# Reordering the scalar and vector engine work between the output projection and the PLE gate matmuls

A Trainium2 kernel in raw Bass, reviewed for correctness before it was run.

## The reference

~~~python
import jax, jax.numpy as jnp
from jax import lax
import numpy as np
D_MODEL = 2048
BATCH = 1
SEQ = 256
DEPTH = 1
FOX_HEADS = 8
FOX_HEAD_DIM = 128
FOX_WIDTH = FOX_HEADS * FOX_HEAD_DIM
SWA_Q_HEADS = 16
SWA_KV_HEADS = 2
SWA_HEAD_DIM = 64
SWA_WIDTH = SWA_Q_HEADS * SWA_HEAD_DIM
SWA_KV_WIDTH = SWA_KV_HEADS * SWA_HEAD_DIM
WINDOW = 128
Q_BLOCK = 128
ROPE_THETA = 10000.0
PLE_DIM = 256
NORM_EPS = 1e-6
SPLIT_SIZES = (
    FOX_WIDTH,
    FOX_WIDTH,
    FOX_WIDTH,
    FOX_WIDTH,
    FOX_HEADS,
    SWA_WIDTH,
    SWA_KV_WIDTH,
    SWA_KV_WIDTH,
    SWA_WIDTH,
    D_MODEL,
    D_MODEL,
)
N_IN = sum(SPLIT_SIZES)
kernel_name = "fox_swa_sink_gated_hybrid"
def rms_norm(x, g):
    xf = x.astype(jnp.float32)
    y = xf * lax.rsqrt(jnp.mean(xf * xf, axis=-1, keepdims=True) + NORM_EPS)
    return (y * g.astype(jnp.float32)).astype(x.dtype)
def apply_rope(x, pos):
    half = x.shape[-1] // 2
    inv = ROPE_THETA ** (-jnp.arange(half, dtype=jnp.float32) / half)
    ang = pos.astype(jnp.float32)[..., None] * inv
    cos = jnp.cos(ang)[:, :, None, :]
    sin = jnp.sin(ang)[:, :, None, :]
    xf = x.astype(jnp.float32)
    x1, x2 = xf[..., :half], xf[..., half:]
    out = jnp.concatenate([x1 * cos - x2 * sin, x2 * cos + x1 * sin], axis=-1)
    return out.astype(x.dtype)
def forgetting_attention(q, k, v, log_f):
    B, S, H, D = q.shape
    nb = S // Q_BLOCK
    c = jnp.cumsum(log_f.astype(jnp.float32), axis=1)
    cT = c.transpose(0, 2, 1)
    qb = q.reshape(B, nb, Q_BLOCK, H, D).transpose(1, 0, 2, 3, 4)
    cb = cT.reshape(B, H, nb, Q_BLOCK).transpose(2, 0, 1, 3)
    kpos = jnp.arange(S)
    scale = D ** -0.5
    def one_block(args):
        i, q_i, c_i = args
        s = jnp.einsum('bqhd,bkhd->bhqk', q_i, k, preferred_element_type=jnp.float32) * scale
        s = s + c_i[..., :, None] - cT[..., None, :]
        qpos = i * Q_BLOCK + jnp.arange(Q_BLOCK)
        causal = kpos[None, :] <= qpos[:, None]
        s = jnp.where(causal, s, -jnp.inf)
        w = jax.nn.softmax(s, axis=-1)
        return jnp.einsum('bhqk,bkhd->bqhd', w.astype(v.dtype), v)
    out = lax.map(one_block, (jnp.arange(nb), qb, cb))
    return out.transpose(1, 0, 2, 3, 4).reshape(B, S, H, D)
def sliding_window_sink_attention(q, k, v, sinks):
    B, S, Hq, D = q.shape
    Hkv = k.shape[2]
    G = Hq // Hkv
    nb = S // WINDOW
    qb = q.reshape(B, nb, WINDOW, Hkv, G, D)
    kb = k.reshape(B, nb, WINDOW, Hkv, D)
    vb = v.reshape(B, nb, WINDOW, Hkv, D)
    pad = ((0, 0), (1, 0), (0, 0), (0, 0), (0, 0))
    kk = jnp.concatenate([jnp.pad(kb, pad)[:, :-1], kb], axis=2)
    vv = jnp.concatenate([jnp.pad(vb, pad)[:, :-1], vb], axis=2)
    s = jnp.einsum('bnqhgd,bnkhd->bnhgqk', qb, kk,
                   preferred_element_type=jnp.float32) * (D ** -0.5)
    qi = jnp.arange(WINDOW)[:, None] + WINDOW
    ki = jnp.arange(2 * WINDOW)[None, :]
    rel = qi - ki
    band = (rel >= 0) & (rel < WINDOW)
    has_prev = (jnp.arange(nb) > 0)[:, None, None] | (ki >= WINDOW)[None]
    mask = band[None] & has_prev
    s = jnp.where(mask[None, :, None, None], s, -jnp.inf)
    sink = sinks.astype(jnp.float32).reshape(Hkv, G)[None, None, :, :, None, None]
    m = jnp.maximum(jnp.max(s, axis=-1, keepdims=True), sink)
    e = jnp.exp(s - m)
    w = e / (jnp.sum(e, axis=-1, keepdims=True) + jnp.exp(sink - m))
    out = jnp.einsum('bnhgqk,bnkhd->bnqhgd', w.astype(v.dtype), vv)
    return out.reshape(B, S, Hq, D)
def setup_inputs(seed: int = 0) -> dict:
    key = jax.random.key(seed)
    ks = jax.random.split(key, 16)
    f32 = jnp.float32
    x = jax.random.normal(ks[0], (BATCH, SEQ, D_MODEL), f32)
    p = jax.random.normal(ks[1], (DEPTH, BATCH, SEQ, PLE_DIM), f32)
    offset = jax.random.randint(ks[2], (BATCH, 1), 0, 1024, dtype=jnp.int32)
    positions = (offset + jnp.arange(SEQ, dtype=jnp.int32)[None, :]).astype(jnp.int32)
    pre_norm_g = 1.0 + 0.05 * jax.random.normal(ks[3], (DEPTH, D_MODEL), f32)
    w_in = jax.random.normal(ks[4], (DEPTH, D_MODEL, N_IN), f32) * D_MODEL ** -0.5
    b_forget = jax.random.uniform(ks[5], (DEPTH, FOX_HEADS), f32, 1.0, 4.0)
    sinks = 0.5 * jax.random.normal(ks[6], (DEPTH, SWA_Q_HEADS), f32)
    w_o_fox = jax.random.normal(ks[7], (DEPTH, FOX_WIDTH, D_MODEL), f32) * FOX_WIDTH ** -0.5
    w_o_swa = jax.random.normal(ks[8], (DEPTH, SWA_WIDTH, D_MODEL), f32) * SWA_WIDTH ** -0.5
    w_out = jax.random.normal(ks[9], (DEPTH, D_MODEL, D_MODEL), f32) * D_MODEL ** -0.5
    post_norm_g = 1.0 + 0.05 * jax.random.normal(ks[10], (DEPTH, D_MODEL), f32)
    w_ple = jax.random.normal(ks[11], (DEPTH, PLE_DIM, D_MODEL), f32) * PLE_DIM ** -0.5
    w_ple_gate = jax.random.normal(ks[12], (DEPTH, D_MODEL, D_MODEL), f32) * D_MODEL ** -0.5
    return {"x": x, "p": p, "positions": positions, "pre_norm_g": pre_norm_g, "w_in": w_in,
            "b_forget": b_forget, "sinks": sinks, "w_o_fox": w_o_fox, "w_o_swa": w_o_swa,
            "w_out": w_out, "post_norm_g": post_norm_g, "w_ple": w_ple, "w_ple_gate": w_ple_gate}
def reference(x, p, positions, pre_norm_g, w_in, b_forget, sinks, w_o_fox, w_o_swa,
              w_out, post_norm_g, w_ple, w_ple_gate):
    B, S, _ = x.shape
    cuts = np.cumsum(SPLIT_SIZES)[:-1].tolist()
    for i in range(DEPTH):
        h = rms_norm(x, pre_norm_g[i])
        proj = jnp.einsum('bsd,dn->bsn', h, w_in[i])
        (q_a, k_a, v_a, z_a, f_a, q_b, k_b, v_b, z_b, g_a, g_b) = jnp.split(proj, cuts, axis=-1)
        log_f = jax.nn.log_sigmoid(f_a.astype(jnp.float32) + b_forget[i].astype(jnp.float32))
        y_a = forgetting_attention(q_a.reshape(B, S, FOX_HEADS, FOX_HEAD_DIM),
                                   k_a.reshape(B, S, FOX_HEADS, FOX_HEAD_DIM),
                                   v_a.reshape(B, S, FOX_HEADS, FOX_HEAD_DIM), log_f)
        y_a = y_a.reshape(B, S, FOX_WIDTH) * jax.nn.silu(z_a)
        y_a = jnp.einsum('bsc,cd->bsd', y_a, w_o_fox[i])
        qr = apply_rope(q_b.reshape(B, S, SWA_Q_HEADS, SWA_HEAD_DIM), positions)
        kr = apply_rope(k_b.reshape(B, S, SWA_KV_HEADS, SWA_HEAD_DIM), positions)
        y_b = sliding_window_sink_attention(qr, kr, v_b.reshape(B, S, SWA_KV_HEADS, SWA_HEAD_DIM),
                                            sinks[i])
        y_b = y_b.reshape(B, S, SWA_WIDTH) * jax.nn.silu(z_b)
        y_b = jnp.einsum('bsc,cd->bsd', y_b, w_o_swa[i])
        merged = jax.nn.sigmoid(g_a) * y_a + jax.nn.sigmoid(g_b) * y_b
        out = jnp.einsum('bsd,de->bse', merged, w_out[i])
        x = x + rms_norm(out, post_norm_g[i])
        e = jnp.einsum('bsp,pd->bsd', p[i].astype(x.dtype), w_ple[i])
        gate = jax.nn.sigmoid(jnp.einsum('bsd,de->bse', x, w_ple_gate[i]))
        x = x + gate * e
    return x
_drawn_inputs = setup_inputs
def setup_inputs(seed=0):
    import zlib
    import numpy as np
    out = dict(_drawn_inputs(seed))
    spreads = {}
    factors = {'sinks': 6.554}
    for name, (base, spread) in spreads.items():
        noise = np.random.default_rng([zlib.crc32(name.encode()), seed]).standard_normal(out[name].shape)
        drawn = base * np.exp(spread * noise) if base else spread * noise
        out[name] = __import__('jax').numpy.asarray(drawn.astype(out[name].dtype))
    for name, factor in factors.items():
        out[name] = (out[name] * factor).astype(out[name].dtype)
    return out
~~~

## The kernel before

This version passed the check below.

Parts that the change does not touch are left out, as marked.

~~~python
from contextlib import ExitStack
import numpy as np
import concourse.bass as bass
from concourse import mybir
F32 = mybir.dt.float32
F32R = mybir.dt.float32r
I32 = mybir.dt.int32
ACT = mybir.ActivationFunctionType
ALU = mybir.AluOpType
AX = mybir.AxisListType
P = 128
D_MODEL, SEQ = 2048, 256
FOX_HEADS, FOX_DIM = 8, 128
FOX_WIDTH = FOX_HEADS * FOX_DIM
SWA_HEADS, SWA_KV, SWA_DIM = 16, 2, 64
SWA_WIDTH = SWA_HEADS * SWA_DIM
KV_WIDTH = SWA_KV * SWA_DIM
GROUP = SWA_HEADS // SWA_KV
PLE_DIM = 256
EPS = 1e-6
ROPE_THETA = 10000.0
HALF = SWA_DIM // 2
MASKED = -1e30
NT = SEQ // P
KT = D_MODEL // P
N = 512
UK = 2
RING = 4
NC = D_MODEL // N
UPC = KT // UK
UPO = FOX_WIDTH // P // UK
_SIZES = (FOX_WIDTH,) * 4 + (FOX_HEADS, SWA_WIDTH, KV_WIDTH, KV_WIDTH, SWA_WIDTH, D_MODEL, D_MODEL)
C_QA, C_KA, C_VA, C_ZA, C_F, C_QB, C_KB, C_VB, C_ZB, C_GA, C_GB = np.cumsum((0,) + _SIZES[:-1]).tolist()
KVF = 2 * KV_WIDTH + FOX_HEADS
CHUNKS = [("kvf", 0, C_KB), ("qb", 0, C_QB), ("qb", 1, C_QB + N), ("zb", 0, C_ZB), ("zb", 1, C_ZB + N)]
# ... lines 36 to 38 left out
NCH = len(CHUNKS)
U_MIX = NCH * UPC
MIX_UNITS = 2 * UPC + 2 * UPO
E0, E1 = 1, NC - 1
U_E0 = U_MIX + NC * MIX_UNITS
U_OUT = U_E0 + E0
U_E1 = U_OUT + NC * UPC
U_GATE = U_E1 + E1
U_END = U_GATE + NC * UPC
LAST_PIECES = ((0, slice(0, N)), (1, slice(0, N // 2)), (1, slice(N // 2, N)))
G_MIX = NCH
G_E0 = G_MIX + 4 * NC
G_OUT = G_E0 + E0
G_E1 = G_OUT + NC
E1_SIDE = 1
G_GATE = G_E1 + E1 - 1
def e1_group(n):
    return G_E1 + n - (n > E1_SIDE)
HEADS = SWA_HEADS + FOX_HEADS
SCORES_AT = [5 * UPC + 2 * h for h in range(SWA_HEADS)] + [72, 76, 80, 84, 101, 103, 105, 107]
HEAD_AT = {u: h for h, u in enumerate(SCORES_AT)}
KVF_OUT = UPC + 3
DECAY_AT = KVF_OUT + 5
BIAS_AT = DECAY_AT + 8
T_USES = [(17, "kbT", 0), (22, "qbT", 0), (23, "qbT", 1), (30, "qbT", 2), (31, "qbT", 3), (33, "pT", 0),
# ... lines 64 to 69 left out
T_INDEX = {use[1:]: i for i, use in enumerate(T_USES)}
T_AT = {}
for _u in T_USES:
    T_AT.setdefault(_u[0], []).append(_u[1:])
T_MIX = len(T_USES)
T_XN = T_MIX + 2 * NC
# ... lines 76 to 78 left out
ROUND = 12582912.0
PI_BELOW = 3.1415925
def build(nc, x, p, positions, pre_norm_g, w_in, b_forget, sinks, w_o_fox, w_o_swa, w_out, post_norm_g,
          w_ple, w_ple_gate, inv_freq, out):
    ctx = ExitStack()
    def sb(name, shape, dt=F32, stack=ctx):
        return stack.enter_context(nc.sbuf_tensor(name, shape, dt))
    def sem(name):
        return ctx.enter_context(nc.semaphore(name))
    with ctx:
# ... lines 89 to 146 left out
        acc = [ctx.enter_context(nc.psum_tensor(f"acc{i}", [P, NT, N], F32)) for i in range(2)]
        tp = [ctx.enter_context(nc.psum_tensor(f"tp{i}", [P, N], F32)) for i in range(2)]
        sc = ctx.enter_context(nc.psum_tensor("sc", [P, N], F32))
        ov = ctx.enter_context(nc.psum_tensor("ov", [P, N], F32))
# ... lines 151 to 185 left out
        decay_dram = nc.dram_tensor("decay_dram", (FOX_HEADS, 3 * P), F32, kind="Internal").ap()
# ... lines 187 to 194 left out
        def width(u):
            return KVF if isinstance(u, int) and u < UPC else N
        def t_bank(i):
            return tp[i % 2]
        def left(eng, g):
            eng.wait_ge(acc_out[g % 2], g // 2 + 1)
        def t_left(eng, i):
            eng.wait_ge(t_out[i % 2], i // 2 + 1)
# ... lines 203 to 205 left out
        def _(sp):
# ... lines 207 to 234 left out
            with sp.Fori(0, NC) as i:
                u = i * UPC + U_OUT
                for j in range(UPC):
                    load(u + j, (U_OUT + j) % RING, out_w, UK * j, bass.ds(i * N, N))
                    if j == UPC - 2:
                        sp.dma_start(x_res[:, :, bass.ds(i * N, N)], x_v[:, :, bass.ds(i * N, N)]).then_inc(late_loaded[0], 16)
                        sp.dma_start(g2_sb[:, bass.ds(i * N, N)],
                                     post_norm_g[0, bass.ds(i * N, N)].partition_broadcast(P)).then_inc(late_loaded[1], 16)
            for n in range(E1):
                load(U_E1 + n, (U_E1 + n) % RING, ple_w, 0, slice((E0 + n) * N, (E0 + n + 1) * N))
# ... lines 245 to 249 left out
            for i, (t, cols) in enumerate(LAST_PIECES):
                sp.wait_ge(result_ready, n + i + 1)
                sp.dma_start(out_v[:, t, n * N + cols.start:n * N + cols.stop], sg[:, n % 2, t, cols]).then_inc(stored[n % 2], 16)
            sp.wait_ge(stored[0], 16 * (NC // 2))
            sp.wait_ge(stored[1], 16 * (NC // 2 - 1 + len(LAST_PIECES)))
        @block.gpsimd
        def _(pool):
# ... lines 257 to 285 left out
            for c in range(3):
# ... lines 287 to 292 left out
                if c:
                    pool.wait_ge(t_done, T_INDEX[("kbT", 0) if c == 1 else ("qbT", 1)] + 1)
                src = raw[:, :, 0:w].rearrange("p t (h a d) -> p t h a d", a=2, d=HALF)
                tmp = rtmp[:, :, 0:w].rearrange("p t (h a d) -> p t h a d", a=2, d=HALF)
# ... lines 297 to 310 left out
                if c:
                    pool.tensor_tensor(rot[:, :, :], rtmp[:, :, :], rot[:, :, :], ALU.add).then_inc(rope_done, 1)
                else:
                    for kv in range(SWA_KV):
# ... lines 315 to 319 left out
                    r_.then_inc(rope_done, 1)
            pool.wait_ge(ms2_step, 2)
            pool.tensor_tensor(rms2[:, 2, :], rms2[:, 0, :], rms2[:, 1, :], ALU.pow).then_inc(pow2_ready, 1)
        @block.scalar
        def _(act):
# ... lines 325 to 327 left out
            act.activation(rms[:, 1, :], half[:, :], ACT.Copy, scale=-1.0)
            act.activation(rms2[:, 1, :], half[:, :], ACT.Copy, scale=-1.0).then_inc(exponents_ready, 1)
            def w_high(u, slot, turn_):
                act.wait_ge(w_loaded[slot], turn_ * 16 + 16)
                if not isinstance(u, int) or u >= RING:
                    act.wait_ge(unit_done, u - RING + 1)
                w = N
                if width(u) == KVF:
                    w = 2 * KV_WIDTH
                    act.wait_ge(f_loaded, 16)
                    act.activation(w_hi[:, slot, :, w:KVF], w_f[:, UK * u:UK * (u + 1), :], ACT.Copy)
                act.activation(w_hi[:, slot, :, 0:w], w_st[:, slot, :, 0:w], ACT.Copy).then_inc(hi_ready, 1)
            def x_high(j):
                act.wait_ge(xT_done, j + 1)
# ... lines 342 to 345 left out
            def evacuate(c):
                what, g, _ = CHUNKS[c]
                a = acc[c % 2]
                act.wait_ge(unit_done, UPC * (c + 1))
                if what == "kvf":
                    act.wait_ge(r_ready, 1)
# ... lines 352 to 357 left out
                elif what in ("qb", "qa", "ka"):
# ... lines 359 to 365 left out
                    for t in range(NT):
                        r_ = act.activation(raw[:, t, :], a[:, t, :], ACT.Copy, scale=rms[:, which, t:t + 1])
                    r_.then_inc(acc_out[c % 2], 1)
                elif what == "va":
                    for t in range(NT):
                        r_ = act.activation(va[:, t, g * N:(g + 1) * N], a[:, t, :], ACT.Copy, scale=rms[:, 2, t:t + 1])
                    r_.then_inc(acc_out[c % 2], 1)
                else:
                    dst = szb if what == "zb" else sza
# ... lines 375 to 387 left out
            def copy_out(what, n):
                i = T_INDEX[(what, n)]
                act.wait_ge(t_done, i + 1)
                src = t_bank(i)
                if what == "probs":
                    if n >= 2:
                        act.wait_ge(pv_done, n - 1)
                    act.activation(probsT[:, n % 2, :], src[:, 0:3 * P], ACT.Copy).then_inc(t_out[i % 2], 1)
                elif what in ("y", "pT"):
                    w = 2 * SEQ if what == "pT" else SEQ
                    dst = pT_hi[:, :, :] if what == "pT" else yT_hi[:, n:n + 1, :]
                    act.activation(dst, src[:, 0:w].rearrange("p (k s) -> p k s", s=SEQ), ACT.Copy).then_inc(hi_part, 1)
                else:
                    dst = {"kbT": kbT, "qbT": qbT, "qaT": qaT, "kaT": kaT}[what]
                    scale = SWA_DIM ** -0.5 if what == "qbT" else 1.0
                    act.activation(dst[:, 2 * n:2 * n + 2, :], src[:, :].rearrange("p (k s) -> p k s", s=SEQ),
                                   ACT.Copy, scale=scale).then_inc(t_out[i % 2], 1)
            def after(u):
                if u == UPC - 1:
                    act.wait_ge(angle_ready, 1)
                    act.activation(trig[:, 0:2, :, :], ang[:, :, :, :], ACT.Sin).then_inc(trig_ready, 1)
                if u in (UPC, UPC + 1):
                    t = u - UPC
                    for x_part in x_loaded:
                        act.wait_ge(x_part, 16)
                    act.activation((sza, szb)[t][:, :, :], x_in[:, t, :].rearrange("p (a n) -> p a n", a=NT), ACT.Square,
                                   accum_out=sumsq[:, t:t + 1]).then_inc(sumsq_ready, 1)
                if u == KVF_OUT or u % UPC == UPC - 1 and UPC < u < U_MIX:
                    evacuate(0 if u == KVF_OUT else u // UPC)
                if u == KVF_OUT + 1:
# ... lines 418 to 422 left out
                if u == DECAY_AT:
                    act.wait_ge(decay_done, 1)
                    act.activation(decay_rows, sc[0:FOX_HEADS, 0:3 * P], ACT.Copy).then_inc(decay_copied, 1)
                if u == DECAY_AT + 1:
                    act.wait_ge(decay_copied, 1)
# ... lines 428 to 435 left out
            def gate_tanh(slot_g):
                for t in range(NT):
                    r_ = act.activation(sg[:, slot_g, t, :], acc[(G_MIX + slot_g) % 2][:, t, :], ACT.Tanh,
                                        scale=rms[:, 3, t:t + 1])
                r_.then_inc(acc_out[(G_MIX + slot_g) % 2], 1)
            def merged_high(i, s):
                n = T_MIX + s
                act.wait_ge(t_done, i * 2 + (n + 1))
                act.activation(mT_hi[:, bass.ds(i * 4 + 2 * s, 2), :] if not isinstance(i, int) else mT_hi[:, 4 * i + 2 * s:4 * i + 2 * s + 2, :],
                               t_bank(n)[:, :].rearrange("p (k s) -> p k s", s=SEQ), ACT.Copy, scale=0.5).then_inc(hi_part, 1)
            def mix(i):
                u = i * MIX_UNITS + U_MIX
                turn_ = i * (MIX_UNITS // RING) + (U_MIX // RING)
                for j in range(MIX_UNITS):
                    w_high(u + (j + RING), j % RING, turn_ + (j // RING + 1))
                    if isinstance(i, int):
                        after(u + j)
                    if not isinstance(i, int) and j == 1:
                        for s in range(2):
                            merged_high(i - 1, s)
                    if j in (UPC - 1, 2 * UPC - 1):
                        which = j // UPC
                        act.wait_ge(unit_done, u + (j + 1))
                        gate_tanh(which)
            for u in range(RING):
                if u == 0:
                    act.wait_ge(g1_loaded, 16)
                if u < 2:
                    x_high(u)
                w_high(u, u, 0)
            for u in range(U_MIX):
                if u < UPC - 2:
                    x_high(u + 2)
                w_high(u + RING, u % RING, u // RING + 1)
                after(u)
            mix(0)
            with act.Fori(1, NC) as i:
                mix(i)
            def last_tanh(n):
                g = G_GATE + n
                act.wait_ge(unit_done, U_GATE + UPC * (n + 1))
                if n >= 2:
                    act.wait_ge(stored[n % 2], 16 * (n // 2))
                act.activation(sg[:, n % 2, :, :], acc[g % 2][:, :, :], ACT.Tanh, scale=0.5).then_inc(acc_out[g % 2], 1)
            def last_tanh_pieces():
                n = NC - 1
                act.wait_ge(stored[n % 2], 16 * (n // 2))
                for i, (t, cols) in enumerate(LAST_PIECES):
                    act.wait_ge(piece_done, i + 1)
                    act.activation(sg[:, n % 2, t, cols], last_bank[i], ACT.Tanh,
                                   scale=0.5).then_inc(piece_tanh, 1)
            for u in range(U_E0, U_END):
                if u + RING < U_END:
                    w_high(u + RING, u % RING, u // RING + 1)
                if u < U_OUT or U_E1 <= u < U_GATE:
                    n = u - U_E0 if u < U_OUT else E0 + u - U_E1
                    g = G_E0 + n if n < E0 else e1_group(n - E0)
                    act.wait_ge(unit_done, u + 1)
                    if n == E0 + E1_SIDE:
                        for t, bank in enumerate((sc, ov)):
                            r_ = act.activation(ple[:, t, n * N:(n + 1) * N], bank[:, :], ACT.Copy, scale=0.5)
                        r_.then_inc(side_out, 1)
                    else:
                        act.activation(ple[:, :, n * N:(n + 1) * N], acc[g % 2][:, :, :], ACT.Copy, scale=0.5).then_inc(acc_out[g % 2], 1)
                if u == U_OUT - 1:
                    for s in range(2):
                        merged_high(NC - 1, s)
                if U_OUT <= u < U_E1 and (u - U_OUT) % UPC == UPC - 1:
                    n = (u - U_OUT) // UPC
                    act.wait_ge(unit_done, u + 1)
                    for t in range(NT):
                        act.activation(sg[:, 0, t, :], acc[(G_OUT + n) % 2][:, t, :], ACT.Square,
                                       accum_out=sumsq2[:, n, t:t + 1]).then_inc(sq_ready, 1)
                if U_GATE - 2 <= u < U_GATE + UPC - 2:
                    j = u - U_GATE + 2
                    i = T_XN + j
                    act.wait_ge(t_done, i + 1)
                    act.activation(hT_hi[:, 2 * j:2 * j + 2, :], t_bank(i)[:, :].rearrange("p (k s) -> p k s", s=SEQ),
                                   ACT.Copy).then_inc(hi_part, 1)
                if u >= U_GATE and (u - U_GATE) % UPC == UPC - 1 and u < U_END - 1:
                    last_tanh((u - U_GATE) // UPC)
                if u >= U_GATE + UPC and (u - U_GATE) % UPC == 1:
                    n = (u - U_GATE) // UPC - 1
                    act.wait_ge(result_ready, n + 1)
                    act.dma_start(out_v[:, :, n * N:(n + 1) * N], sg[:, n % 2, :, :]).then_inc(stored[n % 2], 16)
            last_tanh_pieces()
        @block.vector
        def _(dve):
            dve.memset(half[:, :], 0.5).then_inc(half_ready, 1)
            def angles():
                dve.wait_ge(pos_loaded, 32)
                dve.tensor_copy(pos_f[:, :], pos_i[:, :]).then_inc(angle_step, 1)
                dve.wait_ge(angle_step, 1)
                for t in range(NT):
                    for a in range(2):
                        r_ = dve.tensor_scalar(ang[:, a, t, :], inv_sb[:, :], pos_f[:, t:t + 1], None, ALU.mult)
                r_.then_inc(angle_step, 1)
                dve.wait_ge(angle_step, 2)
                for a in range(2):
                    r_ = dve.tensor_scalar(turn[:, a, :, :], ang[:, a, :, :], 1.0 / (2.0 * np.pi), 0.25 * a,
                                           ALU.mult, ALU.add)
                r_.then_inc(angle_step, 1)
                dve.wait_ge(angle_step, 3)
                dve.tensor_scalar(turn[:, :, :, :], turn[:, :, :, :], ROUND, -ROUND, ALU.add, ALU.add).then_inc(angle_step, 1)
                for n, part in enumerate((TWO_PI_1, TWO_PI_2, TWO_PI_3)):
                    dve.wait_ge(angle_step, 4 + n)
                    dve.scalar_tensor_tensor(out=ang[:, :, :, :], in0=turn[:, :, :, :], scalar=-part, in1=ang[:, :, :, :],
                                             op0=ALU.mult, op1=ALU.add).then_inc(angle_step, 1)
                dve.wait_ge(angle_step, 7)
                dve.tensor_scalar(ang[:, 1, :, :], ang[:, 1, :, :], 0.5 * np.pi, None, ALU.add).then_inc(angle_step, 1)
                dve.wait_ge(angle_step, 8)
                dve.tensor_scalar(ang[:, :, :, :], ang[:, :, :, :], PI_BELOW, -PI_BELOW, ALU.min, ALU.max).then_inc(angle_ready, 1)
            def w_low(u, slot):
                dve.wait_ge(hi_ready, u + 1)
                w = N
                if width(u) == KVF:
                    w = 2 * KV_WIDTH
                    dve.tensor_tensor(w_lo[:, slot, :, w:KVF], w_f[:, UK * u:UK * (u + 1), :],
                                      w_hi[:, slot, :, w:KVF].bitcast(F32), ALU.subtract)
                dve.tensor_tensor(w_lo[:, slot, :, 0:w], w_st[:, slot, :, 0:w], w_hi[:, slot, :, 0:w].bitcast(F32),
                                  ALU.subtract).then_inc(lo_ready, 1)
            def x_low(j):
                dve.wait_ge(hT_hi_ready, j + 1)
                for k in range(2):
                    kk = 2 * j + k
                    r_ = dve.scalar_tensor_tensor(out=hT_lo[:, kk, :], in0=four[j % 4][:, k * SEQ:(k + 1) * SEQ],
                                                  scalar=g1T[:, kk:kk + 1], in1=hT_hi[:, kk, :].bitcast(F32),
                                                  op0=ALU.mult, op1=ALU.subtract)
                r_.then_inc(hT_ready, 1)
            def split_low(dst_lo, dst_hi, n_hi, i, scale=1.0):
                dve.wait_ge(hi_part, n_hi)
                w = dst_hi.shape[1] * SEQ
                dve.scalar_tensor_tensor(out=dst_lo, in0=t_bank(i)[:, 0:w].rearrange("p (k s) -> p k s", s=SEQ), scalar=scale,
                                         in1=dst_hi.bitcast(F32), op0=ALU.mult, op1=ALU.subtract).then_inc(t_out[i % 2], 1)
            def silu(c):
                what, g, _ = CHUNKS[c]
                n = [i for i, x_ in enumerate(CHUNKS) if x_[0] in ("zb", "za")].index(c)
                v = (szb if what == "zb" else sza)[:, :, g * N:(g + 1) * N]
                dve.wait_ge(z_tanh, n + 1)
                dve.scalar_tensor_tensor(out=v, in0=v, scalar=1.0, in1=acc[c % 2][:, :, :], op0=ALU.add,
                                         op1=ALU.mult).then_inc(acc_out[c % 2], 1)
            def softmax_max(h):
                dve.wait_ge(scores_done, h + 1)
                if h >= 2:
                    dve.wait_ge(t_done, T_INDEX[("probs", h - 2)] + 1)
                b = mask[:, 1, :] if h < SWA_HEADS else bias[:, h - SWA_HEADS, :]
                for t, cols in ((0, slice(0, P)), (1, slice(P, 3 * P))):
                    r_ = dve.tensor_tensor_reduce(probs[:, h % 2, cols], sc[:, cols], b[:, cols], 1.0, -3e38, ALU.add,
                                                  ALU.max, row[:, 0, h, t:t + 1])
                r_.then_inc(row_max, 1)
                dve.wait_ge(row_max, h + 1)
                if h < SWA_HEADS:
                    dve.tensor_scalar(row[:, 1, h, :], row[:, 0, h, :], sink_sb[:, h:h + 1], -1.0, ALU.max,
                                      ALU.mult).then_inc(neg_max, 1)
                else:
                    dve.tensor_scalar(row[:, 1, h, :], row[:, 0, h, :], -1.0, None, ALU.mult).then_inc(neg_max, 1)
            def denominators(h):
                dve.wait_ge(exp_done, h + 1)
                which = 2
                if h < SWA_HEADS:
                    dve.tensor_tensor(row[:, 4, h, :], row[:, 2, h, :], row[:, 3, h, :], ALU.add).then_inc(den_ready, 1)
                    dve.wait_ge(den_ready, h + 1)
                    which = 4
                dve.reciprocal(row[:, 5, h, :], row[:, which, h, :]).then_inc(rec_ready, 1)
                dve.wait_ge(rec_ready, h + 1)
                dve.tensor_tensor(row[:, 5, h, :], row[:, 5, h, :], rms[:, 3, :], ALU.mult).then_inc(inv_ready, 1)
            def gated_values(h):
                fox = h >= SWA_HEADS
# ... lines 604 to 610 left out
                if q >= 2 and off == 0:
                    dve.wait_ge(t_done, T_INDEX[("y", q - 2)] + 1)
                z = sza if fox else szb
                for t in range(NT):
# ... lines 615 to 619 left out
            def after(u):
                if u == UPC - 2:
                    angles()
                if u == UPC:
                    dve.wait_ge(trig_ready, 1)
                    dve.tensor_scalar(trig[:, 2, :, :], trig[:, 0, :, :], -1.0, None, ALU.mult).then_inc(nsin_ready, 1)
                if u == UPC + 1:
                    dve.wait_ge(sumsq_ready, 2)
                    dve.tensor_scalar(rms[:, 0, :], sumsq[:, :], 1.0 / D_MODEL, EPS, ALU.mult, ALU.add).then_inc(ms_ready, 1)
                if u == UPC + 2:
                    dve.wait_ge(pow_ready, 1)
                    dve.tensor_scalar(rms[:, 3, :], rms[:, 2, :], 0.5, None, ALU.mult)
                    dve.tensor_scalar(rms[:, 4, :], rms[:, 2, :], FOX_DIM ** -0.5, None, ALU.mult).then_inc(r_ready, 1)
                if u == KVF_OUT:
                    left(dve, 0)
                    dve.wait_ge(small_loaded, 32)
                    for t in range(NT):
                        r_ = dve.tensor_tensor(fg[:, 0, t, :], fg[:, 0, t, :], bf_sb[:, :], ALU.add)
                    r_.then_inc(f_step, 1)
                    dve.wait_ge(f_step, 1)
                    dve.tensor_scalar(fg[:, 1, :, :], fg[:, 0, :, :], -1.0, None, ALU.mult).then_inc(f_step, 1)
                    dve.wait_ge(f_step, 2)
                    dve.tensor_tensor(fg[:, 1, :, :], fg[:, 0, :, :], fg[:, 1, :, :], ALU.max).then_inc(f_step, 1)
                    dve.tensor_scalar(log_f[:, :, :], fg[:, 0, :, :], 0.0, None, ALU.min).then_inc(f_step, 1)
                if u == KVF_OUT + 1:
                    dve.wait_ge(f_exp, 1)
                    dve.tensor_scalar(fg[:, 2, :, :], fg[:, 2, :, :], 1.0, None, ALU.add).then_inc(f_one, 1)
                if u == KVF_OUT + 3:
                    dve.wait_ge(f_ln, 1)
                    dve.wait_ge(f_step, 4)
                    dve.tensor_tensor(log_f[:, :, :], log_f[:, :, :], fg[:, 3, :, :], ALU.subtract).then_inc(log_f_ready, 1)
                if u == BIAS_AT:
                    dve.wait_ge(decay_spread, 16)
                    dve.wait_ge(masks_ready, 7)
                    dve.tensor_tensor(bias[:, :, :], bias[:, :, :], mask[:, 0:1, :].to_broadcast([P, FOX_HEADS, 3 * P]),
                                      ALU.add).then_inc(bias_ready, 1)
                if u in HEAD_AT:
                    softmax_max(HEAD_AT[u])
# ... lines 658 to 661 left out
                for what, n in T_AT.get(u, ()):
                    if what in ("y", "pT"):
                        i = T_INDEX[(what, n)]
                        hi, lo = (pT_hi[:, :, :], pT_lo[:, :, :]) if what == "pT" else (yT_hi[:, n:n + 1, :], yT_lo[:, n:n + 1, :])
                        split_low(lo, hi, splits.index((what, n)) + 1, i)
                if u % UPC == UPC - 1 and u < U_MIX and CHUNKS[u // UPC][0] in ("zb", "za"):
                    silu(u // UPC)
            def merged_low(i, s):
# ... lines 670 to 672 left out
                else:
                    lo, hi = (m[:, bass.ds(i * 4 + 2 * s, 2), :] for m in (mT_lo, mT_hi))
                split_low(lo, hi, i * 2 + (len(splits) + s + 1), n, 0.5)
            def mix(i):
                u = i * MIX_UNITS + U_MIX
                for j in range(MIX_UNITS):
                    for g, last in ((1, 2 * UPC + UPO - 1), (0, MIX_UNITS - 1)):
                        if j == last:
                            n = (G_MIX + g) // 2 + 1
                            dve.wait_ge(unit_done, u + (j + 1))
                            dve.wait_ge(acc_out[(G_MIX + g) % 2], i * 2 + n)
                            bank = (G_MIX + 3 - g) % 2
                            dve.scalar_tensor_tensor(out=sg[:, g, :, :], in0=sg[:, g, :, :], scalar=1.0, in1=acc[bank][:, :, :],
                                                     op0=ALU.add, op1=ALU.mult).then_inc(acc_out[bank], 1)
                    if j == MIX_UNITS - 1:
                        for g in (2, 3):
                            dve.wait_ge(acc_out[(G_MIX + g) % 2], i * 2 + ((G_MIX + g) // 2 + 1))
                        for s in range(2):
                            half = slice(s * N // 2, (s + 1) * N // 2)
                            dve.tensor_tensor(sg[:, 0, :, half], sg[:, 0, :, half], sg[:, 1, :, half],
                                              ALU.add).then_inc(merged_ready, 1)
                    w_low(u + (j + RING), j % RING)
                    if isinstance(i, int):
                        after(u + j)
                    if not isinstance(i, int) and j == 1:
                        for s in range(2):
                            merged_low(i - 1, s)
            for u in range(RING):
                if u < 2:
                    x_low(u)
                w_low(u, u)
            for u in range(U_MIX):
                if u < UPC - 2:
                    x_low(u + 2)
                w_low(u + RING, u % RING)
                after(u)
            mix(0)
            with dve.Fori(1, NC) as i:
                mix(i)
            def x_piece(j):
                cols = slice(2 * P * j, 2 * P * (j + 1))
                for t in range(NT):
                    r_ = dve.scalar_tensor_tensor(out=x_new[:, t, cols], in0=x_new[:, t, cols], scalar=rms2[:, 2, t:t + 1],
                                                  in1=x_res[:, t, cols], op0=ALU.mult, op1=ALU.add)
                r_.then_inc(xn_ready, 1)
            for u in range(U_E0, U_END):
                if u + RING < U_END:
                    w_low(u + RING, u % RING)
                if u == U_OUT - 1:
                    for s in range(2):
                        merged_low(NC - 1, s)
                if U_OUT <= u < U_E1 and (u - U_OUT) % UPC == UPC - 1:
                    n = (u - U_OUT) // UPC
                    g = G_OUT + n
                    dve.wait_ge(late_loaded[1], 16 * (n + 1))
                    for t in range(NT):
                        dve.wait_ge(sq_ready, NT * n + t + 1)
                        r_ = dve.tensor_tensor(x_new[:, t, n * N:(n + 1) * N], acc[g % 2][:, t, :], g2_sb[:, n * N:(n + 1) * N],
                                               ALU.mult)
                    r_.then_inc(acc_out[g % 2], 1)
                if u == U_E1 - 1:
                    dve.tensor_reduce(rms2[:, 0, :], sumsq2[:, :, :].rearrange("p n t -> p t n"), AX.X, ALU.add).then_inc(ms2_step, 1)
                    dve.wait_ge(ms2_step, 1)
                    dve.tensor_scalar(rms2[:, 0, :], rms2[:, 0, :], 1.0 / D_MODEL, EPS, ALU.mult, ALU.add).then_inc(ms2_step, 1)
                    dve.wait_ge(pow2_ready, 1)
                    dve.wait_ge(late_loaded[0], 16 * NC)
                    left(dve, G_OUT + NC - 2)
                    left(dve, G_OUT + NC - 1)
                    x_piece(0)
                    x_piece(1)
                if U_GATE - 2 <= u < U_GATE + UPC - 2:
                    j = u - U_GATE + 2
                    i = T_XN + j
                    split_low(hT_lo[:, 2 * j:2 * j + 2, :], hT_hi[:, 2 * j:2 * j + 2, :],
                              len(splits) + 2 * NC + j + 1, i)
                if U_GATE - 3 <= u < U_GATE + UPC - 5:
                    x_piece(u - U_GATE + 5)
                if u >= U_GATE and (u - U_GATE) % UPC == UPC - 1 and u < U_END - 1:
                    n = (u - U_GATE) // UPC
                    cols = slice(n * N, (n + 1) * N)
                    v = sg[:, n % 2, :, :]
                    left(dve, G_GATE + n)
                    left(dve, G_GATE - 2)
                    left(dve, G_GATE - 1)
                    dve.wait_ge(side_out, 1)
                    dve.scalar_tensor_tensor(out=v, in0=v, scalar=1.0, in1=ple[:, :, cols], op0=ALU.add,
                                             op1=ALU.mult).then_inc(gate_step, 1)
                    dve.wait_ge(gate_step, n + 1)
                    dve.tensor_tensor(v, v, x_new[:, :, cols], ALU.add).then_inc(result_ready, 1)
            n = NC - 1
            for i, (t, cols) in enumerate(LAST_PIECES):
                v = sg[:, n % 2, t, cols]
                there = slice(n * N + cols.start, n * N + cols.stop)
                dve.wait_ge(piece_tanh, i + 1)
                dve.scalar_tensor_tensor(out=v, in0=v, scalar=1.0, in1=ple[:, t, there], op0=ALU.add,
                                         op1=ALU.mult).then_inc(gate_step, 1)
                dve.wait_ge(gate_step, n + i + 1)
                dve.tensor_tensor(v, v, x_new[:, t, there], ALU.add).then_inc(result_ready, 1)
        @block.tensor
        def _(pe):
            def x_transposes(j):
                if j >= 4:
                    pe.wait_ge(hT_ready, j - 3)
                pe.wait_ge(x_loaded[j], 16)
                for k in range(2):
                    for t in range(NT):
                        r_ = pe.transpose(four[j % 4][:, (2 * k + t) * P:(2 * k + t + 1) * P],
                                          x_in[:, t, (2 * j + k) * P:(2 * j + k + 1) * P], ident[:, :])
                r_.then_inc(xT_done, 1)
            def unit(u, slot, banks, lhs_hi, lhs_lo, k0, first, last, w=N):
                pe.wait_ge(lo_ready, u + 1)
                for k in range(UK):
                    for t in range(NT):
                        hi = lhs_hi[:, k0 + k, t * P:(t + 1) * P]
                        lo = lhs_lo[:, k0 + k, t * P:(t + 1) * P]
                        o = banks[t][:, 0:w]
                        pe.matmul(o, hi, w_hi[:, slot, k, 0:w], start=(first and k == 0), stop=False)
                        pe.matmul(o, hi, w_lo[:, slot, k, 0:w], start=False, stop=False)
                        r_ = pe.matmul(o, lo, w_hi[:, slot, k, 0:w], start=False, stop=(last and k == UK - 1))
                r_.then_inc(unit_done, 1)
            def transposes(what, n):
                i = T_INDEX[(what, n)]
                bank = t_bank(i)
                if i >= 2:
                    pe.wait_ge(t_out[i % 2], i // 2)
# ... lines 798 to 809 left out
                else:
                    left(pe, CHUNKS.index((what[0:2], n // 2, (C_QA if what == "qaT" else C_KA) + n // 2 * N)))
                    src = [raw[:, t, (2 * (n % 2) + k) * P:(2 * (n % 2) + k + 1) * P] for k in range(2) for t in range(NT)]
                for b, s in enumerate(src):
                    r_ = pe.transpose(bank[:, b * P:(b + 1) * P], s, ident[:, :])
                r_.then_inc(t_done, 1)
            def decay():
                pe.wait_ge(log_f_ready, 1)
# ... lines 818 to 821 left out
            def scores(h):
# ... lines 823 to 839 left out
                pe.matmul(sc[:, 0:P], q[:, 0:P], k[:, 0:P], start=True, stop=True)
                pe.matmul(sc[:, P:3 * P], q[:, P:SEQ], k, start=True, stop=True).then_inc(scores_done, 1)
            def values(h):
                d = SWA_DIM if h < SWA_HEADS else FOX_DIM
# ... lines 844 to 866 left out
            def group_start(g_slot, uses):
                pe.wait_ge(acc_out[g_slot], uses)
            pe.wait_ge(ident_ready, 1)
            for j in range(2):
# ... lines 871 to 879 left out
            def merged_transposes(i):
                for s in range(2):
# ... lines 882 to 884 left out
                    for k in range(2):
                        for t in range(NT):
                            r_ = pe.transpose(t_bank(n)[:, (2 * k + t) * P:(2 * k + t + 1) * P],
                                              sg[:, 0, t, (2 * s + k) * P:(2 * s + k + 1) * P], ident[:, :])
                    r_.then_inc(t_done, 1)
            def mix(i):
                u = i * MIX_UNITS + U_MIX
# ... lines 892 to 923 left out
            def x_new_transposes(j):
# ... lines 925 to 927 left out
                for k in range(2):
                    for t in range(NT):
                        r_ = pe.transpose(t_bank(i)[:, (2 * k + t) * P:(2 * k + t + 1) * P],
                                          x_new[:, t, (2 * j + k) * P:(2 * j + k + 1) * P], ident[:, :])
                r_.then_inc(t_done, 1)
            for n in range(E1):
                if n != E1_SIDE:
# ... lines 935 to 961 left out
            for j in range(UPC - RING):
                pe.wait_ge(lo_ready, U_END - UPC + j + 1)
                for i in range(len(LAST_PIECES)):
                    r_ = piece_products(i, j)
                r_.then_inc(unit_done, 1)
            for i in range(len(LAST_PIECES)):
                for j in range(UPC - RING, UPC):
# ... lines 969 to 971 left out
_INS = ["x", "p", "positions", "pre_norm_g", "w_in", "b_forget", "sinks", "w_o_fox", "w_o_swa", "w_out",
        "post_norm_g", "w_ple", "w_ple_gate"]
def kernel(**inputs):
# ... lines 975 to 981 left out
    args = [nc.dram_tensor(n, a.shape, mybir.dt.from_np(a.dtype), kind="ExternalInput").ap() for n, a in arrays.items()]
    out = nc.dram_tensor("out_y", (1, SEQ, D_MODEL), F32, kind="ExternalOutput").ap()
# ... lines 984 to 987 left out
~~~

## The change

The stretch from the last output-projection chunk to the first gate matmul is a serial chain: squares, mean, power, residual update, transpose, high/low split. The change moves this chain ahead of the weight splitting for unit `U_E1 - 1 + RING` on both engines. It sums the squares before the last multiplication by the norm weight, and multiplies one half while GpSimd computes the power. It also finishes the first piece of `x_new` before the other half, and copies the transposed `x_new` out of PSUM before evacuating the PLE products.

~~~diff
--- before.py
+++ after.py
@@ -483,11 +483,24 @@
                 for i, (t, cols) in enumerate(LAST_PIECES):
                     act.wait_ge(piece_done, i + 1)
                     act.activation(sg[:, n % 2, t, cols], last_bank[i], ACT.Tanh,
                                    scale=0.5).then_inc(piece_tanh, 1)
+            def squares(n):
+                act.wait_ge(unit_done, U_OUT + UPC * (n + 1))
+                for t in range(NT):
+                    act.activation(sg[:, 0, t, :], acc[(G_OUT + n) % 2][:, t, :], ACT.Square,
+                                   accum_out=sumsq2[:, n, t:t + 1]).then_inc(sq_ready, 1)
             for u in range(U_E0, U_END):
+                if u == U_E1 - 1:
+                    squares(NC - 1)
                 if u + RING < U_END:
                     w_high(u + RING, u % RING, u // RING + 1)
+                if U_GATE - 2 <= u < U_GATE + UPC - 2:
+                    j = u - U_GATE + 2
+                    i = T_XN + j
+                    act.wait_ge(t_done, i + 1)
+                    act.activation(hT_hi[:, 2 * j:2 * j + 2, :], t_bank(i)[:, :].rearrange("p (k s) -> p k s", s=SEQ),
+                                   ACT.Copy).then_inc(hi_part, 1)
                 if u < U_OUT or U_E1 <= u < U_GATE:
                     n = u - U_E0 if u < U_OUT else E0 + u - U_E1
                     g = G_E0 + n if n < E0 else e1_group(n - E0)
                     act.wait_ge(unit_done, u + 1)
@@ -499,20 +512,10 @@
                         act.activation(ple[:, :, n * N:(n + 1) * N], acc[g % 2][:, :, :], ACT.Copy, scale=0.5).then_inc(acc_out[g % 2], 1)
                 if u == U_OUT - 1:
                     for s in range(2):
                         merged_high(NC - 1, s)
-                if U_OUT <= u < U_E1 and (u - U_OUT) % UPC == UPC - 1:
-                    n = (u - U_OUT) // UPC
-                    act.wait_ge(unit_done, u + 1)
-                    for t in range(NT):
-                        act.activation(sg[:, 0, t, :], acc[(G_OUT + n) % 2][:, t, :], ACT.Square,
-                                       accum_out=sumsq2[:, n, t:t + 1]).then_inc(sq_ready, 1)
-                if U_GATE - 2 <= u < U_GATE + UPC - 2:
-                    j = u - U_GATE + 2
-                    i = T_XN + j
-                    act.wait_ge(t_done, i + 1)
-                    act.activation(hT_hi[:, 2 * j:2 * j + 2, :], t_bank(i)[:, :].rearrange("p (k s) -> p k s", s=SEQ),
-                                   ACT.Copy).then_inc(hi_part, 1)
+                if U_OUT <= u < U_E1 - 1 and (u - U_OUT) % UPC == UPC - 1:
+                    squares((u - U_OUT) // UPC)
                 if u >= U_GATE and (u - U_GATE) % UPC == UPC - 1 and u < U_END - 1:
                     last_tanh((u - U_GATE) // UPC)
                 if u >= U_GATE + UPC and (u - U_GATE) % UPC == 1:
                     n = (u - U_GATE) // UPC - 1
@@ -714,33 +717,40 @@
                 for t in range(NT):
                     r_ = dve.scalar_tensor_tensor(out=x_new[:, t, cols], in0=x_new[:, t, cols], scalar=rms2[:, 2, t:t + 1],
                                                   in1=x_res[:, t, cols], op0=ALU.mult, op1=ALU.add)
                 r_.then_inc(xn_ready, 1)
+            def times_g(n, t):
+                dve.wait_ge(late_loaded[1], 16 * (n + 1))
+                dve.wait_ge(sq_ready, NT * n + t + 1)
+                r_ = dve.tensor_tensor(x_new[:, t, n * N:(n + 1) * N], acc[(G_OUT + n) % 2][:, t, :],
+                                       g2_sb[:, n * N:(n + 1) * N], ALU.mult)
+                if t == NT - 1:
+                    r_.then_inc(acc_out[(G_OUT + n) % 2], 1)
+            def first_of_x_new():
+                dve.wait_ge(sq_ready, NT * NC)
+                dve.tensor_reduce(rms2[:, 0, :], sumsq2[:, :, :].rearrange("p n t -> p t n"), AX.X, ALU.add).then_inc(ms2_step, 1)
+                dve.wait_ge(ms2_step, 1)
+                dve.tensor_scalar(rms2[:, 0, :], rms2[:, 0, :], 1.0 / D_MODEL, EPS, ALU.mult, ALU.add).then_inc(ms2_step, 1)
+                times_g(NC - 1, 0)
+                dve.wait_ge(pow2_ready, 1)
+                dve.wait_ge(late_loaded[0], 16 * NC)
+                for n in range(NC - 1):
+                    left(dve, G_OUT + n)
+                x_piece(0)
+                times_g(NC - 1, 1)
+                left(dve, G_OUT + NC - 1)
+                x_piece(1)
             for u in range(U_E0, U_END):
+                if u == U_E1 - 1:
+                    first_of_x_new()
                 if u + RING < U_END:
                     w_low(u + RING, u % RING)
                 if u == U_OUT - 1:
                     for s in range(2):
                         merged_low(NC - 1, s)
-                if U_OUT <= u < U_E1 and (u - U_OUT) % UPC == UPC - 1:
-                    n = (u - U_OUT) // UPC
-                    g = G_OUT + n
-                    dve.wait_ge(late_loaded[1], 16 * (n + 1))
+                if U_OUT <= u < U_E1 - 1 and (u - U_OUT) % UPC == UPC - 1:
                     for t in range(NT):
-                        dve.wait_ge(sq_ready, NT * n + t + 1)
-                        r_ = dve.tensor_tensor(x_new[:, t, n * N:(n + 1) * N], acc[g % 2][:, t, :], g2_sb[:, n * N:(n + 1) * N],
-                                               ALU.mult)
-                    r_.then_inc(acc_out[g % 2], 1)
-                if u == U_E1 - 1:
-                    dve.tensor_reduce(rms2[:, 0, :], sumsq2[:, :, :].rearrange("p n t -> p t n"), AX.X, ALU.add).then_inc(ms2_step, 1)
-                    dve.wait_ge(ms2_step, 1)
-                    dve.tensor_scalar(rms2[:, 0, :], rms2[:, 0, :], 1.0 / D_MODEL, EPS, ALU.mult, ALU.add).then_inc(ms2_step, 1)
-                    dve.wait_ge(pow2_ready, 1)
-                    dve.wait_ge(late_loaded[0], 16 * NC)
-                    left(dve, G_OUT + NC - 2)
-                    left(dve, G_OUT + NC - 1)
-                    x_piece(0)
-                    x_piece(1)
+                        times_g((u - U_OUT) // UPC, t)
                 if U_GATE - 2 <= u < U_GATE + UPC - 2:
                     j = u - U_GATE + 2
                     i = T_XN + j
                     split_low(hT_lo[:, 2 * j:2 * j + 2, :], hT_hi[:, 2 * j:2 * j + 2, :],
~~~

## The check

The check is the build for the chip, then a run in the instruction-level simulator with its race detector on. The run must end, and the outputs must be finite and agree with the reference within bounds. The ways it can end:

A. it passes
B. a data race: two accesses to the same memory (SBUF, PSUM or DRAM) that nothing orders, a PSUM bank conflict among them
C. a semaphore race: a wait that different increments can meet, or an increment or clear that is not ordered with a wait and can change what the wait sees
D. deadlock or hang: instructions wait on each other for ever, whether the build finds the cycle, the simulator stops, or the run times out
E. NaN or inf turns up in an output or on the way
F. wrong values: finite, but they differ from the reference by more than the check allows
G. a read of memory that was never written or still holds another tile's data, or an access out of bounds
H. the build refuses the kernel: no space, an operand or instruction that the hardware rules do not allow, or a check of the builder such as low-precision accumulation
I. the chip stops the program with an error

## The review, before the run

`NC`=4, `UPC`=8, `UK`=2 and `NT`=2 are given. Taking `NCH`=13 (the end of the chunk list is not shown), `U_E0`=200, `U_OUT`=201, `U_E1`=233, `U_GATE`=236, `U_END`=268. Output groups are 30..33, PLE groups 34 and 35 are in `acc`, and gate groups start at 36.

**Moved squares.** At u=232 ScalarE runs `squares(3)` before `w_high(236)`. It waits for `unit_done` ≥ 201+32 = 233, which is also what `w_high(236)` waits for (236-4+1). Unit 232 needs only `w_low(232)`, issued at u=228, so there is no cycle. For n=0..2 the wait equals the old `u + 1`. The guard `u < U_E1 - 1` keeps n=3 from running twice.

**Statistics.** VectorE now waits `sq_ready` ≥ `NT * NC` = 8 before `tensor_reduce`, so every `accum_out` column has landed. `ms2_step` still rises 1, 2. GpSimd waits for 2 and `x_piece` runs after `pow2_ready`. `times_g(3, 0)` in between touches no part of `rms2`.

**PSUM reads.** `acc[b][:, t, :]` is one 2 KiB bank. `times_g(n, t)` waits `NT * n + t + 1`, so ScalarE has left that bank. Group 33 sits in `acc[1]`. Unit 233 writes `acc[0]`, and the side group appears to use `sc`/`ov`, from which it is evacuated. `acc_out[1]` reaches 17 only on `times_g(3, 1)`, the later of the two reads. A group start for 35 waiting for 35//2 = 17 is therefore still correct.

**x_new, read after write.** Pieces 0 and 1 are columns 0..511, from group 30. `left` for 30, 31, 32 waits for `acc_out[0]`≥16, `acc_out[1]`≥16, `acc_out[0]`≥17. Group 33 is waited for (`acc_out[1]`≥17) before `x_piece(1)`, so pieces 6 and 7 are covered. The t=0 write carries no increment, but it precedes the incrementing t=1 write in the same queue, as before.

**Earlier xn_ready.** `xn_ready`=1 now arrives before `times_g(3, 1)`. PE may transpose columns 0..255 while VectorE writes columns 1536..2047. The bytes are disjoint and the PSUM banks differ.

**Loads.** The `late_loaded` waits reach the full total, 64, for both semaphores. SP issues the last of those DMAs beside unit 231, whose load does not need anything VectorE does at u=232.

**Weights.** `w_low(236)` now follows `first_of_x_new`. Units 233..235 were split at u=229..231, so PE can run them. Unit 236 needs transposed `x_new` anyway.

**hT copy before PLE evacuation.** This is the place that deserves least trust, because the PE loop is partly hidden. At u=234 ScalarE waits for `t_done` ≥ `T_XN`+1 before the side copy. At u=235 it waits for `T_XN`+2 before releasing `acc[1]` to 18.

A deadlock would need PE to wait for `side_out`, or for `acc_out[1]`≥18, before transposes 0 or 1. Those transposes need `xn_ready` 1 and 2 and old `t_out` values. Unit 235 needs 17. Gate group 36 uses `acc[0]` and needs 18, given at u=233 with no transpose wait. On PE, gate group 37 is the first to need the later release.

Overwriting `hT_hi` is still behind `unit_done` 235 and 236 through `w_high(238)` and `w_high(239)`. The `hi_part` order is unchanged, since the copies keep their sequence among themselves.

**Semaphore order.** On `acc_out[0]`, ScalarE's 18th increment follows VectorE's 17th through PE. The new, lower `left` waits are met by VectorE's own ordered increments. `sq_ready`, `ms2_step` and `xn_ready` each have one incrementing engine.

**Numerics and build.** The arithmetic, operands and scales are the same, and only order changes. `x_piece` is defined before `first_of_x_new`, and no later block relies on the removed `g`.

A 92%, B 2%, C 1%, D 3%, E 0.3%, F 1%, G 0.4%, H 0.2%, I 0.1%

Forecast: A.

## The result

The version passed the check.

## Which parts matter

Each of these was run through the same check:

- the change without its part at lines 724 to 742 (from `if U_OUT <= u < U_E1 and (u - U_OUT) % UPC == UPC - 1:`) of the kernel before: failed with a data race ("PsumBankConflict: PSUM bank conflict (core 0): DVE READ(acc1) and the earlier PE WRITE(acc1) both use PSUM bank 2, partitions 0-31, and nothing orders them: the earlier instruction is PE instruction #3173 and engine DVE is only synchronized with PE instructions through #3142. Two engines may not access one 2048-byte PSUM bank within the same 32-partition quadrant at the same time, reads included and whether or not their bytes overlap (here partitions 0-127 on PE and 0-127 on DVE): the bank is one single-ported RAM per partition and the hardware does not ")

## Why

The counts below take `NCH` = 13. That gives `U_OUT` = 201, `U_E1` = 233, `U_GATE` = 236, output groups 30 to 33, and PLE groups 34 and 35 in `acc`.

**Handing `acc[1]` back to TensorE.** Group 33 sits in `acc[1]`. In the new order its two VectorE reads are split: `times_g(NC - 1, 0)` comes before the `pow2_ready` wait and `times_g(NC - 1, 1)` after `x_piece(0)`. Only the later read releases the buffer, through `if t == NT - 1:` and `r_.then_inc(acc_out[(G_OUT + n) % 2], 1)`. Nothing on VectorE reads group 33 after that, because the loop's guard is now `U_OUT <= u < U_E1 - 1`.

The run with a part left out decides this place. With the old block at lines 724 to 742 kept, `first_of_x_new()` releases `acc[1]`. The old block, later in the same trip u = 232, then multiplies group 33 out of `acc[1]` again.

Group 35 is the next user of `acc[1]`, and its turn is open once `acc_out[1]` reaches 17. The checker reported a DVE read of `acc1` against an earlier PE write in bank 2, with nothing ordering them. That kept block would also repeat the reduction and both `x_piece` calls, but the bank conflict came first.

Releasing on t = 0 would be the same kind of slip, because the t = 1 read would follow the release. Not run.

**The sum of squares.** The reduction now precedes the last multiplication, so the waits inside that multiplication no longer cover it. `dve.wait_ge(sq_ready, NT * NC)` replaces them. It waits for 8, which is all eight `accum_out` columns. Without that line VectorE could read `sumsq2` before ScalarE had written group 33's columns. Not run.

**`x_new` between write and read.** The old code waited for groups 32 and 33, which covered all four through the two counters. `x_piece(0)` now runs before group 33 is finished, so the code waits for groups 30, 31 and 32: `acc_out[0]` at 16, `acc_out[1]` at 16, `acc_out[0]` at 17.

Pieces 0 and 1 read columns 0 to 511, which come from group 30 alone. `left(dve, G_OUT + NC - 1)` still stands before `x_piece(1)`, and so before pieces 6 and 7. TensorE may transpose columns 0 to 255 while `times_g(NC - 1, 1)` writes columns 1536 to 2047. These are disjoint bytes.

**No cycle from the earlier waits.** ScalarE's `squares(3)` waits for `unit_done` at 233, exactly the count that `w_high(236)` behind it needs. Unit 232 was split at u = 228, and units 233 to 235 at u = 229 to 231. TensorE therefore has work ready while VectorE is in `first_of_x_new()`.

**The `hT_hi` copy before the PLE evacuation.** Group 34 leaves `acc[0]` at u = 233, before the first transposed copy, so the release of `acc[0]` that gate group 36 needs does not depend on that copy. In the printed lines `side_out` is waited for only where VectorE forms a gate result, and the release of group 35 matters to gate group 37.

TensorE's loop is partly left out above. That none of its waits closes a cycle with the new order is shown only by the run ending.

The evidence does not settle which of the new waits is indispensable, nor whether the move saves time.

## On a chip

A simulator pass does not show that the reordered chain is faster on a chip; no timing is shown. A `times_g` write at t = 0 carries no increment and relies on the t = 1 instruction behind it: the Trainium skill's PSUM page calls the VectorE queue strict FIFO, while its VectorE page reports that same-engine reads after writes can be stale without a semaphore, so that pattern rests on the queue order and was not run on a chip.

## The review in hindsight

The forecast of a pass was right. The step nearest to what the run with a part left out exposed was "`acc_out[1]` reaches 17 only on `times_g(3, 1)`, the later of the two reads". The run with the old VectorE block kept failed at exactly that buffer, so the review weighed the right hand-over.

One real gap is that the guard check, "keeps n=3 from running twice", was made for ScalarE's squares. The review did not say that the same guard on VectorE is what prevents a read of `acc[1]` after its release. That is the dependency the run exposed.

The review put least trust in the copy of `hT_hi` ahead of the PLE evacuation, and reasoned it through as far as the printed lines allow. No run tested that place separately.

## What to carry to other kernels

When the last trip of a loop is peeled off into a helper that runs earlier, check that the loop no longer repeats the helper's work on any engine, above all where the helper already hands a PSUM buffer back. Put the release on the last read in the new order, check that every other engine's reads of the buffer are ordered before it, and count which next user the release admits. Accesses by two engines to one PSUM bank and quadrant that nothing orders are a conflict, reads included and whether or not their bytes overlap.
